# A change to a kernel

A Trainium2 kernel in Tile. Each change is traced through the code before it is run; then its result is given, and at the end why.

## The inputs

From the reference program:

~~~python
D_MODEL = 1024
BATCH = 1
SEQ = 256
DEPTH = 1
MEM_LEN = 256
SSD_HEADS = 16
SSD_HEAD_DIM = 64
SSD_INNER = SSD_HEADS * SSD_HEAD_DIM
SSD_GROUPS = 4
SSD_STATE = 128
SSD_CONV = 4
SSD_CHUNK = 128
SSD_XBC = SSD_INNER + 2 * SSD_GROUPS * SSD_STATE
ATT_HEADS = 16
ATT_HEAD_DIM = 64
ATT_WIDTH = ATT_HEADS * ATT_HEAD_DIM
KV_RANK = 256
IDX_HEADS = 16
IDX_DIM = 64
TOPK_MAX = 256
Q_BLOCK = 128
MEM_HEADS = 4
MEM_HEAD_DIM = D_MODEL // MEM_HEADS
D_FF = 2816
ALPHA = (2.0 * DEPTH) ** 0.25
BETA = (8.0 * DEPTH) ** -0.25
LN_EPS = 1e-5
RMS_EPS = 1e-6
IN_SPLITS = (D_MODEL, D_MODEL, SSD_INNER, SSD_XBC, SSD_HEADS,
             ATT_WIDTH, KV_RANK, IDX_HEADS * IDX_DIM, IDX_DIM, IDX_HEADS)
D_IN = 2 * D_MODEL + SSD_INNER + SSD_XBC + SSD_HEADS + ATT_WIDTH + KV_RANK + IDX_HEADS * IDX_DIM + IDX_DIM + IDX_HEADS
_first_inputs = first_inputs
_narrow_inputs = first_inputs
DEPTH_2 = 2
CHUNK = 64
N_A_LAYERS = DEPTH_2 // 2
N_B_LAYERS = DEPTH_2 - N_A_LAYERS
TOP_K = 2
def setup_inputs(seed=0):
    out = dict(first_inputs(seed))
    for name, value in second_inputs(seed + 1).items():
        if name != "x":
            out[name + "_2"] = value
    for name, value in third_inputs(seed + 2).items():
        if name != "x":
            out[name + "_3"] = value
    return out
def setup_inputs(seed=0):
    import zlib
    import numpy as np
    out = dict(_drawn_inputs(seed))
    spreads = {}
    factors = {'q_norm_a_3': 8.0,
     'k_norm_a_3': 8.0,
     'q_norm_b_3': 8.0,
     'k_norm_cmp_3': 8.0,
     'k_norm_sel_3': 8.0,
     'k_norm_win_3': 8.0,
     'cmp_pos_k_3': 8.0,
     'cmp_pos_v_3': 6.624}
    for name, (base, spread) in spreads.items():
        noise = np.random.default_rng([zlib.crc32(name.encode()), seed]).standard_normal(out[name].shape)
        drawn = base * np.exp(spread * noise) if base else spread * noise
        out[name] = jnp.asarray(drawn.astype(out[name].dtype))
    for name, factor in factors.items():
        out[name] = (out[name] * factor).astype(out[name].dtype)
    return out
~~~

## The kernel

This version passes the check below. Parts that the changes do not touch are left out, as marked.

~~~python
import math
from contextlib import ExitStack
from functools import partial
import numpy as np
import concourse.bass as bass
import concourse.tile as tile
from concourse import mybir
F32 = mybir.dt.float32
F32R = mybir.dt.float32r
I32 = mybir.dt.int32
U8 = mybir.dt.uint8
AF = mybir.ActivationFunctionType
OP = mybir.AluOpType
AX = mybir.AxisListType
PSUM = bass.MemoryType.PSUM
S = 256
D = 1024
NEG = -1e30
class K:
    def __init__(self, tc, ctx, inp):
        self.tc, self.nc, self.inp = tc, tc.nc, inp
        pool = lambda name, bufs, **kw: ctx.enter_context(tc.tile_pool(name=name, bufs=bufs, **kw))
        self.raw = pool("raw", 4)
        self.wh = pool("wh", 4)
        self.wl = pool("wl", 4)
        self.big = pool("big", 12)
        self.work = pool("work", 1)
        self.small = pool("small", 3)
        self.const = pool("const", 1)
        self.mm = pool("mm", 3, space=PSUM)
        self.ps = pool("ps", 5, space=PSUM)
# ... lines 32 to 38 stand in the diff
            t = self.const.tile(list(src.shape), F32, name="c_" + name)
            if queue is not None:
                queue.dma_start(t, src)
            else:
                self.load(t, src)
            self.consts[name] = t
        return self.consts[name]
    def u8(self, dtype=F32, name="u8"):
# ... lines 47 to 53 left out
    def w(self, kb, shape=None, dtype=F32, name="w"):
        t = self.work.tile([128, 256 * kb], dtype, name=name, tag=f"w{kb}", bufs={1: 7, 2: 4, 4: 5}[kb])
        if shape is None or len(shape) == 1:
            return t if shape is None else t[:, :shape[0]]
        names = "abcd"[:len(shape)]
        return t[:, :int(np.prod(shape))].rearrange(f"p ({' '.join(names)}) -> p {' '.join(names)}", **dict(zip(names, shape)))
    def bcast(self, src, n, name):
        t = self.w(1 if n <= 256 else 4, [n], F32, name)
        self.load(t, bass.AP(tensor=src.tensor, offset=src.offset, ap=[[0, 128], [1, n]]))
        return t
    def load(self, dst, src):
        if self.mark is None:
            self.nc.sync.dma_start(dst, src)
        else:
            with self.tc.issue_after(self.mark.ins):
                self.nc.sync.dma_start(dst, src)
    def split(self, H, L, src):
        self.nc.scalar.copy(H, src)
        self.nc.vector.tensor_tensor(L, src, H, op=OP.subtract)
# ... lines 73 to 78 stand in the diff
        for c0, m in segs:
            if callable(w):
                self.mark = w(rv[:, :, o:o + m], k0, g, c0, m)
            else:
# ... lines 83 to 97 stand in the diff
            f()
    def evacuate(self, todo):
        self.flush()
        self.pend = [f for f in [f() for f in todo] if callable(f)]
    @staticmethod
    def extent(blk):
        return (blk[0][0], sum(m for _, m in blk)) if isinstance(blk, list) else blk
    def linear(self, xs, w, cols, evac, tiles=2, rows=128):
        nc = self.nc
        kn = len(xs)
        for blk in cols:
            segs = blk if isinstance(blk, list) else [blk]
            n = sum(m for _, m in segs)
            sub = [(c, min(512, n - c)) for c in range(0, n, 512)]
            acc = [[self.mm.tile([128, 512], F32, name="mm") for _ in sub] for _ in range(tiles)]
            step = 8 if n <= 256 else min(4, 2048 // n)
            group = 8 if tiles == 2 else step
            starts = [0] + list(range(kn % group or group, kn, group))
            for k0, k1 in zip(starts, starts[1:] + [kn]):
                g = k1 - k0
                ws = []
                for j in range(0, g, step):
                    ws += self.weights(w, k0 + j, min(step, g - j), blk)
                for t in range(tiles):
                    for j in range(g):
                        h, l = (v[:, t, :rows] for v in xs[k0 + j])
                        first, last = k0 + j == 0, k0 + j == kn - 1
                        wh, wl = ws[j]
                        for i, (c, m) in enumerate(sub):
                            p = acc[t][i][:rows, :m]
                            nc.tensor.matmul(p, h, wh[:, c:c + m], start=first, stop=False)
                            nc.tensor.matmul(p, h, wl[:, c:c + m], start=False, stop=False)
                        for i, (c, m) in enumerate(sub):
                            nc.tensor.matmul(acc[t][i][:rows, :m], l, wh[:, c:c + m], start=False, stop=last)
            col = lambda i: segs[i][0] if len(segs) == len(sub) else segs[0][0] + sub[i][0]
            self.evacuate([partial(evac, t, col(i), sub[i][1], acc[t][i][:rows, :sub[i][1]]) for t in range(tiles) for i in range(len(sub))])
    def linear_t(self, xs, w, cols, evac, pairs=False):
        nc = self.nc
        kn = len(xs)
        for blk in cols:
            c0, n = self.extent(blk)
            m = n // 128
            acc = [self.mm.tile([128, 2, 256], F32, name="mm") for _ in range((m + 1) // 2)]
            for k0 in range(0, kn, 4):
                g = min(4, kn - k0)
                ws = self.weights(w, k0, g, blk)
                for i in range(m):
                    s = slice(i * 128, i * 128 + 128)
                    o = acc[i // 2][:, i % 2].rearrange("p (t n) -> p t n", t=2)
                    for j in range(g):
                        h, l = xs[k0 + j]
                        k = k0 + j
                        wh, wl = ws[j]
                        first = k == 0 and i % 2 == 0
                        nc.tensor.matmul(o, wh[:, s], h, start=first, stop=False, skip_group_check=True)
                        nc.tensor.matmul(o, wh[:, s], l, start=False, stop=False, skip_group_check=True)
                        nc.tensor.matmul(o, wl[:, s], h, start=False, stop=(k == kn - 1), skip_group_check=True)
            if pairs:
                self.evacuate([partial(evac, c0 + i * 256, acc[i]) for i in range(m // 2)])
            else:
                self.evacuate([partial(evac, c0 + i * 128, acc[i // 2][:, i % 2]) for i in range(m)])
# ... lines 159 to 161 left out
    def transpose_split(self, src, t, out, c0, n, pool=None):
        nc = self.nc
        ident = self.const_in("ident")
        for c in range(0, n, 4):
            m = min(4, n - c)
            p = (pool or self.ps).tile([128, 4, 128], F32, name="ps" if pool is None else "mm")
            for j in range(m):
                nc.tensor.transpose(p[:, j], src[:, (c + j) * 128:(c + j + 1) * 128], ident)
            a = c0 + c
            H, L = out
            self.split(H[:, t, a:a + m], L[:, t, a:a + m], p[:, :m])
    def split_tokens(self, x, n=8, pool=None):
        out = [(self.operand("xh"), self.operand("xl")) for _ in range((n + 7) // 8)]
        for t in range(2):
            for i, o in enumerate(out):
                m = min(8, n - 8 * i)
                self.transpose_split(x[:, t, i * 1024:i * 1024 + m * 128], t, o, 0, m, pool)
        return self.pairs(out, n)
# ... lines 180 to 182 left out
    def rstd(self, out, var, eps, scale=1.0):
        nc = self.nc
        r, n = var.shape
        v = self.small.tile([128, n], F32, name=f"var{n}")[:r]
        if scale == 1.0:
            nc.vector.tensor_scalar(v, var, eps, None, op0=OP.add)
        else:
            nc.vector.tensor_scalar(v, var, scale, eps, op0=OP.mult, op1=OP.add)
        nc.gpsimd.tensor_tensor(out, v, self.mhalf[:r].to_broadcast([r, n]) if n > 1 else self.mhalf[:r], op=OP.pow)
    def setup(self):
# ... lines 193 to 197 left out
        one = self.const.tile([128, 1], F32, name="ones")
        self.nc.gpsimd.memset(one, 1.0)
        self.ones = one.to_broadcast([128, 128])
        self.nc.scalar.copy(self.small.tile([128, 1], F32, name="first"), one)
# ... lines 202 to 206 left out
    def normalize(self, r, stats, eps, gb, out):
        nc = self.nc
        g, b = gb
        mv = self.small.tile([128, 2], F32, name="mv")
        nc.vector.bn_aggr(mv, stats)
        rs = self.small.tile([128, 1], F32, name="rs")
        self.rstd(rs, mv[:, 1:2], eps)
        for c in range(0, D, 512):
            o = slice(c, c + 512)
            nc.vector.scalar_tensor_tensor(r[:, o], r[:, o], mv[:, 0:1], g[:, o], op0=OP.subtract, op1=OP.mult)
            nc.vector.scalar_tensor_tensor(out[:, o], r[:, o], rs, b[:, o], op0=OP.mult, op1=OP.add)
# ... lines 218 to 229 left out
    def ffn(self, xs, w_in, w_out, hidden, make):
        nc = self.nc
        n = hidden // 128
        tiles = [(self.operand("hh"), self.operand("hl")) for _ in range((n + 7) // 8)]
        for c0 in range(0, hidden, 512):
            w = min(512, hidden - c0)
            sg = self.w(4, [2, 512], name="sg")
            def gate(t, c, m, p):
# ... lines 238 to 256 left out
    def silu(self, out, x, n, scale=None, half=0.5):
        nc = self.nc
        t = self.work.tile([128, 512], F32, name="tanh", bufs=2)[:, :n]
        nc.scalar.activation(t, x, AF.Tanh, scale=half)
# ... lines 261 to 267 left out
        nc.scalar.activation(out, x, AF.Tanh, scale=half)
# ... lines 269 to 288 left out
def attend64(k, t, q, key, addend, value, finish, more=None):
# ... lines 290 to 325 left out
def dsa(k, xs, sm, w_in, kv_norm_w, w_uk, w_uv):
# ... lines 327 to 347 left out
    for t in range(2):
        c = sm[:, t, 16:272]
        junk = k.w(1, name="junk")
        ss = k.small.tile([128, 1], F32, name="ss")
        nc.vector.scalar_tensor_tensor(junk, c, 1.0, c, op0=OP.mult, op1=OP.mult, accum_out=ss)
        rs = k.small.tile([128, 1], F32, name="rs")
        k.rstd(rs, ss, 1e-6, 1.0 / 256)
        nc.vector.scalar_tensor_tensor(c, c, rs, kvw, op0=OP.mult, op1=OP.mult)
# ... lines 356 to 379 left out
    later = k.const_in("spos")
# ... lines 381 to 445 left out
def ssd(k, sm, xc, sz, dt_bias, a_log, d_skip, norm_w):
    nc = k.nc
    ident, tri = k.const_in("ident"), k.const_in("tri")
    small = lambda name, shape=(2, 16): k.small.tile([128] + list(shape), F32, name=name, bufs=1)
    dtb, al, ds = small("dtb", (16,)), small("al", (16,)), small("ds", (16,))
    for t, src in ((dtb, dt_bias), (al, a_log), (ds, d_skip)):
        k.load(t, bass.AP(tensor=src.tensor, offset=src.offset, ap=[[0, 128], [1, 16]]))
    raw = small("raw")
# ... lines 454 to 532 left out
    nw = k.bcast(norm_w, D, "nw")
    for t in range(2):
        ss = k.small.tile([128, 4], F32, name="ss4")
        rs = k.small.tile([128, 4], F32, name="rs4")
        for g in range(4):
            o = slice(g * 256, g * 256 + 256)
            nc.vector.tensor_tensor(y[:, t, o], y[:, t, o], sz[:, t, o], op=OP.mult)
            junk = k.w(1, name="junk")
# ... lines 541 to 589 left out
        p = k.mm.tile([128, 2, 256], F32, name="mm")
# ... lines 591 to 609 left out
def hybrid_layer(k, x, a):
# ... lines 611 to 613 left out
    norm = lambda n: k.layer_norm_params(w(n + "_g"), w(n + "_b"))
# ... lines 615 to 618 left out
    xs = k.split_tokens(x1)
    w_in = w("w_in")
# ... lines 621 to 644 left out
    mv = k.tok("mv")
# ... lines 646 to 652 left out
    x3 = k.tok("x3")
    memory_xattn(k, k.split_tokens(x2), mkt, mv, w("w_mq"), w("w_mo"), k.residual_norm(x2, alpha, 1e-5, norm("ln3"), x3),
                 lambda: values(1536, 2048))
    x4 = k.tok("x4")
# ... lines 657 to 659 left out
def retention(k, xs, w_in, w_out, evac):
# ... lines 661 to 677 left out
    k.linear_t(xs, w_in, blocks(0, 1024), rotate(q), pairs=True)
    k.linear_t(xs, w_in, blocks(1024, 2048), rotate(kk), pairs=True)
# ... lines 680 to 689 left out
    def gated(t, c, n, g):
# ... lines 691 to 699 left out
        mv = k.small.tile([128, 2], F32, name="mv")
        rs = k.small.tile([128, 1], F32, name="rs")
        nc.vector.bn_stats(s, p)
        nc.vector.bn_aggr(mv, s)
        k.rstd(rs, mv[:, 1:2], 1e-5)
        y = k.w(2, [512], F32, "ry")
        nc.vector.tensor_scalar(y, p, mv[:, 0:1], rs, op0=OP.subtract, op1=OP.mult)
        nc.vector.tensor_tensor(y, y, sg, op=OP.mult)
        return lambda: k.transpose_split(y, t, ys[h // 2], h % 2 * 4, 4)
    k.linear(xs, w_in, blocks(4096, 6144), gated)
    k.flush()
    k.linear(k.pairs(ys, 16), w_out, blocks(0, 1024), evac)
def stick_breaking(k, xs, w_kv, w_q, w_out, evac):
    nc = k.nc
    rtri, sneg = (k.load_rows(k.inp["c_" + n], 1, n) for n in ("nrtri", "sneg"))
    spos = k.const_in("spos")
    kt, qt, v = k.act8(F32, "sk"), k.act8(F32, "sq"), k.tok("sv")
    values = lambda c0, c1: k.linear(xs, w_kv, blocks(c0, c1), lambda t, c, n, p: nc.scalar.copy(v[:, t, c - 1024:c - 1024 + n], p))
# ... lines 718 to 720 left out
    def evac_q(c, p):
        last[:] = [nc.scalar.activation(qt[:, c // 128], p, AF.Copy, scale=0.125)]
# ... lines 723 to 726 left out
    s0, s1 = slice(0, 128), slice(128, 256)
    es = [k.u8(F32, "sbe")[:, :4 * 384].rearrange("p (h n) -> p h n", n=384) for _ in range(4)]
    for h in range(16):
        o = slice(64 * (h % 2), 64 * (h % 2) + 64)
# ... lines 731 to 738 left out
        nc.scalar.activation(a, a, AF.Exp, scale=-1.0)
# ... lines 740 to 742 left out
        nc.vector.tensor_tensor(d, d, spos[:, None, :].to_broadcast([128, 2, 128]), op=OP.mult)
# ... lines 744 to 746 left out
        nc.vector.tensor_tensor(e[:, 128:384].rearrange("p (m n) -> p m n", m=2), p[:, 128:384].rearrange("p (m n) -> p m n", m=2),
                                sneg[:, None, :].to_broadcast([128, 2, 128]), op=OP.add)
# ... lines 749 to 751 left out
    for h0 in range(0, 16, 4):
        po = k.ps.tile([128, 2, 256], F32, name="ps")
        for h in range(h0, h0 + 4):
            o = slice(64 * (h % 2), 64 * (h % 2) + 64)
            e = es[h // 4][:, h % 4]
            po_h = po[o, (h - h0) // 2]
            hv = slice(h * 64, h * 64 + 64)
# ... lines 759 to 761 left out
        c = slice(h0 // 2, h0 // 2 + 2)
        k.split(ys[0][0][:, :, c], ys[0][1][:, :, c], po.rearrange("p c (t n) -> p t c n", t=2))
    k.linear(k.pairs(ys, 8), w_out, blocks(0, 1024), evac)
CAP = 96
CAPS = [96] * 5 + [64] * 3
PAIRS = [(0, 5), (1, 6), (2, 7), (3, 4)]
LEAD = 4
def expert(k, pool, xg, o, cap, w_in, w_out, hidden, evac, first=None, midway=None):
# ... lines 770 to 773 left out
    hs = [k.u8(F32, "eh")[:, :16 * cap].rearrange("p (c t) -> p c t", c=16) for _ in range(2)]
# ... lines 775 to 778 left out
    def accumulators():
        name = "mm" if pool is k.mm else "ps"
        return [pool.tile([128, 512], F32, name=name) for _ in range(groups)]
# ... lines 782 to 784 left out
        for c in range(m):
            nc.tensor.transpose(p[:, c], h[0:64, c * 128:c * 128 + 128], ident[0:64, 0:64])
        dst = hidden_units(c0 // 128, 2 * m)[:, :, g * 32:g * 32 + 32].rearrange("p (s c) t -> p c s t", s=2)
        nc.vector.tensor_copy(dst, p.rearrange("p c (s t) -> p c s t", s=2))
    pend = []
    def flush():
        for f in pend:
            f()
# ... lines 793 to 799 stand in the diff
    for c0 in starts:
        w = min(1024, hidden - c0)
        sub = w // 2
        acc = accumulators()
        per = 1024 // w
        for c in range(0, 8, per):
            raw = piece().rearrange("p (k g n) -> p k g n", k=per, g=2)
            for i in range(per):
                src = w_in[(c + i) * 128:(c + i) * 128 + 128].rearrange("p (g n) -> p g n", g=2)[:, :, c0:c0 + w]
                k.mark = nc.sync.dma_start(raw[:, i], src)
            for g in range(groups):
                for i in range(per):
                    for j in range(4):
                        nc.tensor.matmul(acc[g][32 * j:32 * j + 32, :sub], xg[:, c + i, o + 32 * g:o + 32 * g + 32],
                                         raw[:, i, j // 2, j % 2 * sub:j % 2 * sub + sub], start=(c + i == 0), stop=(c + i == 7),
                                         tile_position=(0, 32 * j), skip_group_check=True)
            if c + per == 2:
                flush()
            if c + per == 8:
                for g in range(groups):
                    h = k.wl.tile([128, 1024], F32, name="wl")[:, :512]
                    nc.scalar.activation(h[64:128, :sub], acc[g][0:64, :sub], AF.Silu)
                    nc.vector.tensor_tensor(h[0:64, :sub], h[64:128, :sub], acc[g][64:128, :sub], op=OP.mult)
                    pend.append(partial(turn, g, h, c0, sub))
# ... lines 824 to 827 left out
    for i in range(0, n, 2):
        raw = piece().rearrange("p (g n) -> p g n", g=2)
        k.mark = nc.sync.dma_start(raw, w_out[i * 128:i * 128 + 256].rearrange("(g p) n -> p g n", p=128))
        for g in range(groups):
            for j in range(4):
                c = i + j // 2
                nc.tensor.matmul(acc[g][32 * j:32 * j + 32], hidden_units(c)[:, 0, 32 * g:32 * g + 32],
                                 raw[:, j // 2, j % 2 * 512:j % 2 * 512 + 512], start=(i == 0), stop=(i == n - 2),
# ... lines 836 to 843 left out
def moe(k, x, xs, w_router, w_in, w_out, y, before_rest):
# ... lines 845 to 847 left out
    iota = k.load_rows(k.inp["c_iota"], 1, "iota")
    low = k.load_rows(k.inp["c_low"], 1, "low")
    hidden = w_out.shape[1]
    small = lambda name, shape=(2, 8), dtype=F32: k.small.tile([128] + list(shape), dtype, name=name, bufs=1)
    wr = k.w(1, [8, 8], F32, "wr")
    k.load(wr, w_router.rearrange("(c p) e -> p c e", p=128))
    wrh, wrl = k.w(1, [8, 8], F32R, "wrh"), k.w(1, [8, 8], F32R, "wrl")
    k.split(wrh, wrl, wr)
# ... lines 856 to 869 left out
    sel, gate = small("sel"), small("gate")
    a, b = k.w(1, [2, 8, 8], F32, "cmp"), k.w(1, [2, 8, 8], F32, "cmp")
    others = lg[:, :, None, :].to_broadcast([128, 2, 8, 8])
    own = lg[:, :, :, None].to_broadcast([128, 2, 8, 8])
    nc.vector.tensor_tensor(a, others, own, op=OP.is_gt)
    nc.vector.tensor_tensor(b, others, own, op=OP.is_equal)
    nc.vector.tensor_tensor(b, b, low.rearrange("p (a b) -> p a b", a=8)[:, None].to_broadcast([128, 2, 8, 8]), op=OP.mult)
# ... lines 877 to 881 left out
    nc.vector.tensor_tensor(gate, lg, mx[:, :, None].to_broadcast([128, 2, 8]), op=OP.subtract)
    nc.scalar.activation(gate, gate, AF.Exp)
    nc.vector.tensor_tensor(gate, gate, sel, op=OP.mult)
    nc.vector.tensor_reduce(ss, gate, axis=AX.X, op=OP.add)
    nc.vector.reciprocal(ss, ss)
    nc.vector.tensor_tensor(gate, gate, ss[:, :, None].to_broadcast([128, 2, 8]), op=OP.mult)
# ... lines 888 to 891 left out
    slot = small("slot")
    nc.vector.scalar_tensor_tensor(slot, sel, -1e4, p[:, 0:16].rearrange("p (t e) -> p t e", t=2), op0=OP.mult, op1=OP.add)
    nc.vector.tensor_scalar(slot, slot, 9999.0, None, op0=OP.add)
# ... lines 895 to 898 left out
    rows = lambda v: v[:, :, None].to_broadcast([128, 8, 8])
    cols = lambda v: v[:, None, :].to_broadcast([128, 8, 8])
# ... lines 901 to 905 left out
    nc.vector.tensor_tensor(a[:, 0], cols(length), rows(length), op=OP.is_gt)
    nc.vector.tensor_tensor(b[:, 0], cols(length), rows(length), op=OP.is_equal)
# ... lines 908 to 910 left out
    at = k.w(1, [8, 8], F32, "at")
    nc.vector.tensor_tensor(at, cols(rank), rows(eight), op=OP.is_equal)
    def ordered(name, v):
        a, out = square(), small(name)
        for t in range(2):
            nc.vector.tensor_tensor(a[:, t], at, cols(v[:, t]), op=OP.mult)
        nc.vector.tensor_reduce(out, a, axis=AX.X, op=OP.add)
        return out
    slots, gates = ordered("slots", slot), ordered("gates", gate)
    a = square()
    nc.vector.tensor_tensor(a[:, 0], at, cols(eight), op=OP.mult)
    number = small("number", (8,), I32)
    with nc.allow_low_precision("small whole numbers"):
        nc.vector.tensor_reduce(number, a[:, 0], axis=AX.X, op=OP.add)
    caps, beyond, over = small("caps", (8,)), small("beyond", (8,)), small("over", (1,))
    for i, cap in enumerate(CAPS):
        if i == 0:
            nc.vector.tensor_scalar(caps, at[:, 0], float(cap), None, op0=OP.mult)
        else:
# ... lines 930 to 940 stand in the diff
    def pick(P, o, cap, col, off):
        for t in range(2):
            nc.vector.tensor_scalar(P[:, t, o:o + cap], iota[:, off:off + cap], col(t), None, op0=OP.is_equal)
    def gather(P, n):
        xg = k.u8(F32, "xg")[:, :8 * n].rearrange("p (c n) -> p c n", c=8)
        for c in range(0, 8, 2):
            p = k.ps.tile([128, 2, 256], F32, name="ps")
            for j in range(2):
                for i in range(2):
                    for t in range(2):
                        nc.tensor.matmul(p[:, j, :n], xt[i][:, t, (c + j) * 128:(c + j) * 128 + 128], P[:, t, :n],
                                         start=(i + j + t == 0), stop=(i + t == 2), skip_group_check=True)
            nc.scalar.copy(xg[:, c:c + 2], p[:, :, :n])
        return xg
    def back(P, o, cap):
        pt = k.w(1, [2, 128], F32R, "pback")
        p = k.ps.tile([128, 2, 128], F32, name="ps")
        for t in range(2):
            nc.tensor.transpose(p[:cap, t], P[:, t, o:o + cap].bitcast(F32), ident)
        nc.any.tensor_copy(pt[:cap], p[:cap])
        return pt
    def dense(P, w):
        def first(h):
            sg = k.w(4, [2, 512], F32, "sg")
            parts = [k.w(4, [2, 512], F32R, n) for n in ("dh", "dl")]
            def gate(t, c, m, p):
                nc.scalar.activation(sg[:, t], p, AF.Silu)
            def up(t, c, m, p):
                nc.vector.tensor_tensor(sg[:, t], sg[:, t], p, op=OP.mult)
                k.split(parts[0][:, t], parts[1][:, t], sg[:, t])
            k.linear(xs, w, [(0, 512)], gate)
            k.linear(xs, w, [(hidden, 512)], up)
            p = k.ps.tile([128, 4, CAP], F32, name="ps")
            for c in range(4):
                for i in range(2):
                    for t in range(2):
                        nc.tensor.matmul(p[:, c], parts[i][:, t, c * 128:c * 128 + 128], P[:, t, 0:CAP],
                                         start=(c + i + t == 0), stop=(i + t == 2), skip_group_check=True)
            nc.scalar.copy(h[:, 0:4], p)
        return first
    stats = small("mstats", (2, 2, 6))
    def run(pool, xg, o, cap, wi, wo, pt, g, last, first=None, midway=None):
        made = []
        def evac(i, p):
            if not made:
                made.append(k.w(4, [2, 512], F32, "res"))
            res = made[0]
            odd = k.wh.tile([128, 1024], F32, name="wh")[:, :512]
            nc.scalar.copy(odd[:64], p[64:128])
            for c in range(2):
                nc.vector.tensor_tensor(res[32 * i:32 * i + 32, c], odd[32 * c:32 * c + 32], p[32 * c:32 * c + 32], op=OP.add)
        yield from expert(k, pool, xg, o, cap, wi, wo, hidden, evac, first, midway)
        f = [v.tile([128, 1024], F32R, name=m).rearrange("p (c n) -> p c n", c=2) for v, m in ((k.wh, "wh"), (k.wl, "wl"))]
        k.split(f[0][:cap], f[1][:cap], made[0][:cap])
        for c in range(2):
            for t in range(2):
                q = k.ps.tile([128, 512], F32, name="ps")
                for i in range(2):
                    nc.tensor.matmul(q, pt[:cap, t], f[i][:cap, c], start=(i == 0), stop=(i == 1))
                o = slice(c * 512, c * 512 + 512)
                nc.vector.scalar_tensor_tensor(y[:, t, o], q, g(t), y[:, t, o], op0=OP.mult, op1=OP.add)
                if last:
                    nc.vector.bn_stats(stats[:, t, c], y[:, t, o])
    def pair(two):
        P = k.w(2, [2, sum(CAPS[r] for r in two)], F32R, "P")
        o = 0
        pts = []
        for r in two:
            pick(P, o, CAPS[r], lambda t: slots[:, t, r:r + 1], 0)
            pts.append(back(P, o, CAPS[r]))
            o += CAPS[r]
        return P, gather(P, o), pts
    def numbered(r):
        with tc.issue_after(k.mark.ins):
            e = nc.values_load(number[0:1, r:r + 1], engines=[mybir.EngineType.SP], min_val=0, max_val=7)
# ... lines 1016 to 1023 stand in the diff
        for i, r in enumerate(two):
# ... lines 1025 to 1052 stand in the diff
    nc = k.nc
    w = lambda n: a[n + "_2"]
    alpha = 4.0 ** 0.25
    norm = lambda n, i: k.layer_norm_params(w(n + "_g")[i], w(n + "_b")[i])
    x1 = k.tok("x1")
    retention(k, k.split_tokens(x), w("ret_w_in")[0], w("ret_w_out")[0], k.residual_norm(x, alpha, 1e-5, norm("ln_mix", 0), x1))
    x2 = k.tok("x2")
    k.ffn(k.split_tokens(x1), w("ffn_w_in")[0], w("ffn_w_out")[0], 2816,
          lambda: k.residual_norm(x1, alpha, 1e-5, norm("ln_ffn", 0), x2))
    x3 = k.tok("x3")
    stick_breaking(k, k.split_tokens(x2), w("sb_w_kv"), w("sb_w_q")[0], w("sb_w_out")[0],
                   k.residual_norm(x2, alpha, 1e-5, norm("ln_mix", 1), x3))
    y = k.tok("moe_y")
# ... lines 1066 to 1079 stand in the diff
    tab = k.small.tile([33, 16], F32, name="rel", bufs=1)
    nc.gpsimd.memset(tab, 1.0)
    k.load(tab[:32], rel_bias)
    hot = k.w(2, [384], F32, "hot")
    k.load(hot[:33], k.inp["c_buckets"])
    p = k.ps.tile([128, 512], F32, name="ps")
    nc.tensor.matmul(p[:16, :384], tab, hot[:33], start=True, stop=True)
    row = k.w(2, [384], F32, "brow")
    nc.vector.tensor_copy(row[:16], p[:16, :384])
    dram = nc.dram_tensor("bias_rows", [128, 16, 384], F32, kind="Internal").ap()
    nc.scalar.dma_start(dram.rearrange("p h n -> h p n"), row[:16, None, :].to_broadcast([16, 128, 384]))
    return dram
def windows(k, kv2, pc):
# ... lines 1093 to 1097 left out
    parts = k.w(4, [2, 16, 32], F32R, "wins")
    k.split(parts[:, 0], parts[:, 1], win.rearrange("p m g c -> p m (g c)"))
    return [(parts[:, 0, m:m + 1], parts[:, 1, m:m + 1]) for m in range(16)]
def compress(k, xs, w1, w2):
    nc = k.nc
    hid = k.w(1, name="hid")
    k.linear(xs, w1, [(0, 256)], lambda t, c, n, p: nc.scalar.activation(hid[:32], p, AF.Gelu_apprx_tanh), tiles=1, rows=32)
# ... lines 1105 to 1112 left out
def third_params(k, a):
    nc = k.nc
    w = lambda n: a[n + "_3"][0]
    gr = k.w(1, [2, 64], F32, "gr")
    for i, n in enumerate(("q_norm_a", "k_norm_a", "q_norm_b", "k_norm_sel", "k_norm_win")):
        k.load(gr[i:i + 1], bass.AP(tensor=w(n).tensor, offset=w(n).offset, ap=[[0, 1], [0, 2], [1, 64]]))
    p = k.ps.tile([128, 512], F32, name="ps")
    nc.tensor.transpose(p[:, :5], gr[:5].rearrange("p a b -> p (a b)"), k.const_in("ident")[:5, :5])
    gains = k.small.tile([128, 5], F32, name="gains", bufs=1)
    nc.vector.tensor_copy(gains, p[:, :5])
    for i in (0, 2):
        nc.vector.tensor_scalar(gains[:, i:i + 1], gains[:, i:i + 1], 0.125, None, op0=OP.mult)
    pos = []
    for n in ("cmp_pos_k", "cmp_pos_v"):
        pr = k.w(1, [128], F32, "pr")
        k.load(pr[:16], w(n).rearrange("(m l) d -> m (l d)", l=2))
        p = k.ps.tile([128, 512], F32, name="ps")
        nc.tensor.transpose(p[:, :16], pr[:16], k.const_in("ident")[:16, :16])
# ... lines 1131 to 1144 stand in the diff
    return each, (k.pairs([parts], 8),) + tuple([v[:, t:t + 1] for t in range(2)] for v in (rs, half))
def third_block(k, x, a, rows, params, entry, out):
    nc = k.nc
    w = lambda n: a[n + "_3"][0]
    ident = k.const_in("ident")
    w_in = w("w_in")
    gains, pos = params
    xs, rms, hrms = entry
    def inv_norm(t, p, n):
        sq = k.w(2, [n, 64], F32, "sq")
        nc.scalar.activation(sq, p.rearrange("p (h d) -> p h d", d=64), AF.Square, scale=rms[t])
        ss, rs = k.small.tile([128, n], F32, name=f"hss{n}"), k.small.tile([128, n], F32, name=f"hrs{n}")
        nc.vector.tensor_reduce(ss, sq, axis=AX.X, op=OP.add)
        k.rstd(rs, ss, 1e-6, 1.0 / 64)
        return rs
    def to_features(n, dst, t, gain):
        p = k.ps.tile([128, 4, 128], F32, name="ps")
        m = n.shape[-1] // 128
        for j in range(m):
            nc.tensor.transpose(p[:, j], n[:, j * 128:j * 128 + 128], ident)
        nc.scalar.activation(dst[:, :, t * 128:t * 128 + 128], p[:, :m], AF.Copy, scale=gain)
    def normed(dst, gain):
        def evac(t, c, m, p):
            n = k.w(2, [512], F32, "hn")
            nc.scalar.activation(n, p, AF.Copy, scale=rms[t])
            rs = inv_norm(t, p, 8)
            def rest():
                v = n.rearrange("p (h d) -> p h d", d=64)
                nc.vector.tensor_tensor(v, v, rs[:, :, None].to_broadcast([128, 8, 64]), op=OP.mult)
# ... lines 1174 to 1179 left out
    gb = k.small.tile([128, 2, 24], F32, name="gb", bufs=1)
    def twice(t, p, o, dst, gain=None):
        rs = inv_norm(t, p[:, o:o + 128], 2) if gain is not None else None
        n = k.w(1, [2, 2, 64], F32, "tw")
        nc.vector.tensor_scalar(n, p[:, o:o + 128].rearrange("p (g d) -> p g d", g=2)[:, :, None, :].to_broadcast([128, 2, 2, 64]),
                                rms[t], None, op0=OP.mult)
        def features():
            for g in range(2):
                nc.vector.tensor_scalar(n[:, g], n[:, g], rs[:, g:g + 1], None, op0=OP.mult)
# ... lines 1189 to 1198 left out
        return both if gain is None else features
    def mixed(t, c, n, p):
        if c == 2560:
            todo = [twice(t, p, i * 128, kv2[:, i]) for i in range(2)] + [twice(t, p, 256, qkb[:, 4:6], gains[:, 3:4])]
            nc.scalar.activation(vt[:, t, 512:640], p[:, 384:512], AF.Copy, scale=rms[t])
            return lambda: [f() for f in todo]
        else:
            todo = twice(t, p, 0, qkb[:, 6:8], gains[:, 4:5])
# ... lines 1207 to 1213 stand in the diff
    bias = [k.act8(F32, f"bias{j}") for j in range(2)]
    for j in range(2):
        k.load(bias[j], bass.AP(tensor=rows.tensor, offset=rows.offset + 127 + 8 * 384 * j, ap=[[16 * 384 - 1, 128], [384, 8], [1, 256]]))
    ht, w2 = compress(k, wins[0], w("cmp_w1_k"), w("cmp_w2_k"))
    p = k.ps.tile([128, 512], F32, name="ps")
    for c in range(2):
        nc.tensor.matmul(p[:32, :64], ht[:, c], w2[:, c], start=(c == 0), stop=(c == 1))
    gc = k.w(1, [64], F32, "gc")
    k.load(gc, bass.AP(tensor=w("k_norm_cmp").tensor, offset=w("k_norm_cmp").offset, ap=[[0, 128], [1, 64]]))
    kn = k.w(1, [2, 64], F32, "kn")
    ss, rs = k.small.tile([128, 1], F32, name="ss"), k.small.tile([128, 1], F32, name="rs")
    nc.vector.tensor_copy(kn[:32, 0], p[:32, :64])
    nc.vector.scalar_tensor_tensor(kn[:32, 1], kn[:32, 0], 1.0, kn[:32, 0], op0=OP.mult, op1=OP.mult, accum_out=ss[:32])
    k.rstd(rs[:32], ss[:32], 1e-6, 1.0 / 64)
    for j in (1, 0):
        nc.vector.scalar_tensor_tensor(kn[:32, j], kn[:32, 0], rs[:32], gc[:32], op0=OP.mult, op1=OP.mult)
    p = k.ps.tile([128, 512], F32, name="ps")
    nc.tensor.transpose(p[:, :32], kn[:32].rearrange("p a b -> p (a b)"), ident[:32, :32])
    kct = k.small.tile([128, 2, 16], F32, name="kct", bufs=1)
    nc.vector.tensor_copy(kct.rearrange("p a b -> p (a b)"), p[:, :32])
    k.linear(xs, w_in, [(0, 512)], normed(qka[:, 0:4], gains[:, 0:1]))
    k.linear(xs, w_in, [(512, 512)], normed(qka[:, 4:8], gains[:, 1:2]))
    zs = k.tok("zs")
    k.linear(xs, w_in, [(1536, 512)], lambda t, c, n, p: k.silu(zs[:, t, 0:512], p, 512, rms[t], hrms[t]))
# ... lines 1238 to 1248 left out
    k.sigmoid(gb, gb)
    y = k.tok("y")
    k.claim(nc, y)
    valid = k.load_rows(k.inp["c_cvalid"], 1, "cvalid")
    for t in range(2):
        ts = slice(t * 128, t * 128 + 128)
        yb = y[:, t, 512:1024].rearrange("p (h d) -> p h d", h=8)
        gate = gb[:, t].rearrange("p (h c) -> p h c", c=3)
        pp = [k.ps.tile([128, 4, 16], F32, name="ps") for _ in range(2)]
        for h_ in range(8):
            o = slice(64 * (h_ % 2), 64 * (h_ % 2) + 64)
# ... lines 1260 to 1262 left out
        ok = valid[:, t * 32:t * 32 + 15][:, None, :].to_broadcast([128, 8, 15])
        no = valid[:, t * 32 + 16:t * 32 + 31][:, None, :].to_broadcast([128, 4, 15])
# ... lines 1265 to 1269 left out
        nc.vector.tensor_tensor(sc, sc, mx[:, :, None].to_broadcast([128, 8, 15]), op=OP.subtract)
# ... lines 1271 to 1274 left out
        nc.vector.tensor_tensor(sums, sums, gate[:, :, 0], op=OP.mult)
# ... lines 1276 to 1284 left out
        nc.vector.tensor_tensor(yb, p.rearrange("p g (h d) -> p (g h) d", d=64), sums[:, :, None].to_broadcast([128, 8, 64]), op=OP.mult)
    for t in range(2):
# ... lines 1287 to 1289 left out
        gate = gb[:, t].rearrange("p (h c) -> p h c", c=3)
        add = lambda j: lambda h: bias[j][:, h, 256 - ns:]
        def finish_a(po, ri):
            nc.vector.tensor_tensor(ya, po, ri[:, :, None].to_broadcast([128, 8, 64]), op=OP.mult)
        def finish_b(c):
            def finish(po, ri):
                nc.vector.tensor_tensor(ri, ri, gate[:, :, c], op=OP.mult)
                u = k.w(2, [8, 64], F32, "ob")
                nc.vector.tensor_tensor(u, po, ri[:, :, None].to_broadcast([128, 8, 64]), op=OP.mult)
                nc.vector.tensor_tensor(yb, yb, u, op=OP.add)
            return finish
        half = lambda h_: slice(64 * (h_ % 2), 64 * (h_ % 2) + 64)
# ... lines 1302 to 1305 left out
    k.linear(xs, w_in, [(3352, 512)], lambda t, c, n, p: k.silu(zs[:, t, 512:1024], p, 512, rms[t], hrms[t]))
    gm = [k.tok("gm") for _ in range(2)]
# ... lines 1308 to 1359 left out
def build(tc, a, out):
    with ExitStack() as ctx:
# ... lines 1362 to 1368 left out
        x, params, entry = second_block(k, x, a)
# ... lines 1370 to 1382 left out
~~~

## The check

Each version is built for the chip and then run in the instruction-level simulator with its race detector on. The run must end, and the outputs must be finite and agree with the reference within bounds. A version can fail by a data race, a semaphore race, a deadlock, NaN or inf, wrong values, a read of memory that it has not written, or a refusal by the build. The simulator fills memory that was never written with NaN and refuses most reads of bytes that still belong to an earlier tile. Tile gives a tile its slot at its first write; tiles of one tag take their slots in the order in which the code first writes them, while other ready work may be reordered; a deadlock over slots is found when the kernel is built.

## Change 1, to the kernel above

~~~diff
--- before.py
+++ after.py
@@ -32,7 +32,8 @@
         self.consts = {}
         self.mark = None
         self.pend = []
-        self.pieces = 0
+        self.pieces, self.rooms = 0, 4
+        self.ready = {}
     def const_in(self, name, queue=None):
         if name not in self.consts:
             src = self.inp["c_" + name]
@@ -73,6 +74,24 @@
     def weights(self, w, k0, g, cols):
         segs = cols if isinstance(cols, list) else [cols]
         n = sum(m for _, m in segs)
+        raw = self.ready.pop((k0, str(cols)), None)
+        if raw is None:
+            raw = self.fetch(w, k0, g, cols)
+        out = []
+        per = 4 if n <= 256 else 2 if n <= 512 else 1
+        for j in range(0, g, per):
+            m = min(per, g - j)
+            H = self.wh.tile([128, 1024], F32R, name="wh")
+            L = self.wl.tile([128, 1024], F32R, name="wl")
+            self.split(H[:, :m * n], L[:, :m * n], raw[:, j * n:(j + m) * n])
+            out += [(H[:, i * n:(i + 1) * n], L[:, i * n:(i + 1) * n]) for i in range(m)]
+        return out
+    def ahead(self, w, cols):
+        for k0 in range(0, 8, 4):
+            self.ready[k0, str(cols)] = self.fetch(w, k0, 4, cols)
+    def fetch(self, w, k0, g, cols):
+        segs = cols if isinstance(cols, list) else [cols]
+        n = sum(m for _, m in segs)
         raw = self.raw.tile([128, 2048], F32, name="wr")
         rv = raw[:, :g * n].rearrange("p (g n) -> p g n", g=g)
         o = 0
@@ -83,15 +102,7 @@
                 src = w[k0 * 128:(k0 + g) * 128, c0:c0 + m].rearrange("(g p) n -> p g n", p=128)
                 self.mark = self.nc.sync.dma_start(rv[:, :, o:o + m], src)
             o += m
-        out = []
-        per = 4 if n <= 256 else 2 if n <= 512 else 1
-        for j in range(0, g, per):
-            m = min(per, g - j)
-            H = self.wh.tile([128, 1024], F32R, name="wh")
-            L = self.wl.tile([128, 1024], F32R, name="wl")
-            self.split(H[:, :m * n], L[:, :m * n], raw[:, j * n:(j + m) * n])
-            out += [(H[:, i * n:(i + 1) * n], L[:, i * n:(i + 1) * n]) for i in range(m)]
-        return out
+        return raw
     def flush(self):
         todo, self.pend = self.pend, []
         for f in todo:
@@ -793,7 +804,7 @@
         pend.clear()
     def piece():
         k.pieces += 1
-        if k.pieces % 7 < 4:
+        if k.pieces % 7 < k.rooms:
             return k.raw.tile([128, 2048], F32, name="wr")
         return k.u8(F32, "wr")
     starts = list(range(512 if first else 0, hidden, 1024))
@@ -930,11 +941,13 @@
             nc.vector.scalar_tensor_tensor(caps, at[:, i], float(cap), caps, op0=OP.mult, op1=OP.add)
     nc.vector.tensor_tensor(beyond, cnt, caps, op=OP.subtract)
     nc.vector.tensor_reduce(over, beyond, axis=AX.X, op=OP.max)
-    more = small("more", (2,), I32)
-    for i in range(2):
-        nc.vector.tensor_scalar(more[:, i:i + 1], over, CAP * i + 0.5, 8.0, op0=OP.is_gt, op1=OP.mult)
-    late = small("late")
-    nc.vector.tensor_tensor(late, slot, caps[:, None, :].to_broadcast([128, 2, 8]), op=OP.subtract)
+    more, far = small("more", (1,), I32), small("far", (1,))
+    nc.vector.tensor_scalar(far, over, CAP + 0.5, 8.0, op0=OP.is_gt, op1=OP.mult)
+    nc.vector.tensor_scalar(over, over, 0.5, 8.0, op0=OP.is_gt, op1=OP.mult)
+    nc.vector.tensor_tensor(more, over, far, op=OP.add)
+    late = small("late", (2, 2, 8))
+    nc.vector.tensor_tensor(late[:, :, 0], slot, caps[:, None, :].to_broadcast([128, 2, 8]), op=OP.subtract)
+    nc.vector.tensor_scalar(late[:, :, 1], late[:, :, 0], float(CAP), None, op0=OP.subtract)
     xt = [k.u8(F32R, n).rearrange("p (t d) -> p t d", t=2) for n in ("xth", "xtl")]
     for t in range(2):
         k.split(xt[0][:, t], xt[1][:, t], x[:, t])
@@ -1016,8 +1029,12 @@
         return [w[bass.ds(e, 1)].rearrange("e d h -> (e d) h") for w in (w_in, w_out)]
     made = [pair(PAIRS[0])]
     weights = [(w_in[0], w_out[0])]
+    loops = []
     def prepare(n):
-        made.append(pair(PAIRS[n]))
+        if n < 4:
+            made.append(pair(PAIRS[n]))
+        else:
+            loops.append(nc.values_load(more[0:1, 0:1], min_val=0, max_val=16))
     for n, two in enumerate(PAIRS):
         P, xg, pts = made[n]
         going = []
@@ -1025,28 +1042,28 @@
             wi, wo = (w_in[0], w_out[0]) if r == 0 else numbered(r)
             going.append(run((k.mm, k.ps)[i], xg, CAPS[two[0]] * i, CAPS[r], wi, wo, pts[i],
                              partial(lambda r, t: gates[:, t, r:r + 1], r), r == PAIRS[-1][1],
-                             dense(P, wi) if r == 0 else None, partial(prepare, n + 1) if i and n < 3 else None))
+                             dense(P, wi) if r == 0 else None, partial(prepare, n + 1) if i else None))
             for _ in range(0 if i else LEAD):
                 next(going[0])
         done = object()
         while going:
             going = [g for g in reversed(going) if next(g, done) is not done][::-1]
     before_rest()
-    for r in range(2):
-        k.mark = None
-        n = nc.values_load(more[0:1, r:r + 1], min_val=0, max_val=8)
-        with tc.For_i(0, n, 1) as e:
-            one = k.small.tile([128, 8], F32, name="one")
-            nc.sync.dma_start(one, k.inp["c_ident"][bass.ds(e, 1), 0:8].to_broadcast([128, 8]))
-            col, junk = k.small.tile([128, 2, 2], F32, name="ecol"), k.small.tile([128, 8], F32, name="ejunk")
-            for t in range(2):
-                for i, m in enumerate((late, gate)):
-                    nc.vector.scalar_tensor_tensor(junk, m[:, t], 1.0, one, op0=OP.mult, op1=OP.mult, accum_out=col[:, t, i:i + 1])
-            P = k.w(2, [2, 2 * CAP], F32R, "P")
-            pick(P, 0, CAP, lambda t: col[:, t, 0:1], CAP * r)
-            for _ in run(k.mm, gather(P, CAP), 0, CAP, w_in[bass.ds(e, 1)].rearrange("e d h -> (e d) h"), w_out[bass.ds(e, 1)].rearrange("e d h -> (e d) h"),
-                back(P, 0, CAP), lambda t: col[:, t, 1:2], True):
-                pass
+    k.mark = None
+    k.rooms = 0
+    with tc.For_i(0, loops[0], 1) as e:
+        one = k.small.tile([128, 2, 8], F32, name="one", bufs=1)
+        nc.sync.dma_start(one, k.inp["c_ident"][bass.ds(e, 1), 0:16].rearrange("o (r e) -> o r e", r=2).to_broadcast([128, 2, 8]))
+        col, junk = k.small.tile([128, 2, 2], F32, name="ecol", bufs=1), k.small.tile([128, 2, 8], F32, name="ejunk", bufs=1)
+        for t in range(2):
+            for i, m in enumerate((late[:, t], gate[:, t, None, :].to_broadcast([128, 2, 8]))):
+                nc.vector.scalar_tensor_tensor(junk, m, 1.0, one, op0=OP.mult, op1=OP.mult, accum_out=col[:, t, i:i + 1])
+        wi, wo = (w[bass.ds(e % 8, 1)].rearrange("e d h -> (e d) h") for w in (w_in, w_out))
+        P = k.w(2, [2, 2 * CAP], F32R, "P")
+        pick(P, 0, CAP, lambda t: col[:, t, 0:1], 0)
+        for _ in run(k.mm, gather(P, CAP), 0, CAP, wi, wo, back(P, 0, CAP), lambda t: col[:, t, 1:2], True):
+            pass
+    k.rooms = 4
     k.mark = None
     return stats
 def second_block(k, x, a):
@@ -1066,14 +1083,24 @@
     for t in range(2):
         nc.scalar.mul(y[:, t], x3[:, t], alpha)
     later = []
-    stats = moe(k, x3, k.split_tokens(x3), w("moe_w_router")[0], w("moe_w_in")[0], w("moe_w_out")[0], y,
-        lambda: later.extend((norm("ln_ffn", 1), third_params(k, a))))
-    gb, (nw, *params) = later
+    def before_rest():
+        g, b = norm("ln_ffn", 1)
+        nw, *params = third_params(k, a)
+        gw, bw = nw, k.w(4, name="bw")
+        nc.gpsimd.tensor_tensor(bw, b, nw, op=OP.mult)
+        nc.gpsimd.tensor_tensor(gw, g, nw, op=OP.mult)
+        k.ahead(a["w_in_3"][0], THIRD_FIRST)
+        later.extend(((g, b), (gw, bw), params))
+    stats = moe(k, x3, k.split_tokens(x3), w("moe_w_router")[0], w("moe_w_in")[0], w("moe_w_out")[0], y, before_rest)
+    gb, gw, params = later
     x4 = k.tok("x4")
-    each, entry = third_entry(k, x4, nw)
+    each, entry = third_entry(k, x4)
     for t in range(2):
-        k.normalize(y[:, t], stats[:, t], 1e-5, gb, x4[:, t])
-        each(t)
+        mv = k.small.tile([128, 2], F32, name="mv")
+        nc.vector.bn_aggr(mv, stats[:, t])
+        rs = k.small.tile([128, 1], F32, name="rs")
+        k.rstd(rs, mv[:, 1:2], 1e-5)
+        each(t, y[:, t], mv[:, 0:1], rs, gw, gb)
     return x4, params, entry
 def bias_rows(k, rel_bias):
     nc = k.nc
@@ -1131,14 +1158,20 @@
         pos.append(k.small.tile([128, 16], F32, name=n, bufs=1))
         nc.vector.tensor_copy(pos[-1], p[:, :16])
     return k.bcast(w("norm_w"), D, "nw"), gains, pos
-def third_entry(k, x, nw):
+THIRD_FIRST = (2560, 512)
+def third_entry(k, x):
     nc = k.nc
     h = k.tok("h")
     parts = (k.operand("xh"), k.operand("xl"))
     ss, rs, half = (k.small.tile([128, 2], F32, name=n, bufs=1) for n in ("xss", "xrs", "xhalf"))
-    def each(t):
-        nc.vector.tensor_tensor(h[:, t], x[:, t], nw, op=OP.mult)
-        k.transpose_split(h[:, t], t, parts, 0, 8)
+    def each(t, y, mean, scale, gw, gb):
+        for (g, b), out in ((gw, h[:, t]), (gb, x[:, t])):
+            for c in range(0, D, 512):
+                o = slice(c, c + 512)
+                nc.vector.scalar_tensor_tensor(out[:, o], y[:, o], mean, g[:, o], op0=OP.subtract, op1=OP.mult)
+                nc.vector.scalar_tensor_tensor(out[:, o], out[:, o], scale, b[:, o], op0=OP.mult, op1=OP.add)
+            if g is gw[0]:
+                k.transpose_split(h[:, t], t, parts, 0, 8)
         nc.scalar.activation(h[:, t], x[:, t], AF.Square, accum_out=ss[:, t:t + 1])
         k.rstd(rs[:, t:t + 1], ss[:, t:t + 1], 1e-6, 1.0 / D)
         nc.gpsimd.tensor_scalar(half[:, t:t + 1], rs[:, t:t + 1], 0.5, None, op0=OP.mult)
@@ -1207,7 +1240,7 @@
             nc.scalar.activation(vt[:, t, 640:768], p[:, 128:256], AF.Copy, scale=rms[t])
             nc.vector.tensor_scalar(gb[:, t], p[:, 256:280], rms[t], None, op0=OP.mult)
             return todo
-    k.linear(xs, w_in, [(2560, 512), (3072, 280)], mixed)
+    k.linear(xs, w_in, [THIRD_FIRST, (3072, 280)], mixed)
     k.linear(xs, w_in, [(2048, 512)], normed(qkb[:, 0:4], gains[:, 2:3]))
     wins = [windows(k, kv2[:, i], pos[i]) for i in range(2)]
     k.linear(xs, w_in, [(1024, 512)], lambda t, c, n, p: nc.scalar.activation(vt[:, t, 0:512], p, AF.Copy, scale=rms[t]))
~~~

### Trace

1. The hunks, in order.
- `__init__`: adds `rooms = 4` and the dictionary `ready`.
- `weights` is cut into `fetch` (DMA into a `raw` tile, tag "wr", 4 slots) and the split; `ahead` stores two fetched tiles.
- `piece`: compares with `k.rooms`.
- Routing: `more` becomes one I32 count, `far` is new, `over` is overwritten, `late` becomes [128,2,2,8].
- `prepare(4)` loads `more` into registers during the last pair.
- Two `For_i` loops of up to 8 trips become one of up to 16, with `rooms = 0`; `one` and `ejunk` are [128,2,8]; `e % 8` picks the expert.
- `before_rest`: GpSimd products `bw`, `gw` (tag w4, 5 slots), then `ahead`.
- `third_entry.each` forms `h` and `x` from `y`.
- The first `linear` of `third_block` uses `THIRD_FIRST`.

2. Prefetch keys. `ahead` stores (0,"(2560, 512)") and (4,"(2560, 512)"), g=4 each, 4×512 = 2048 columns, a full tile. In `linear`, n=512 gives step = min(4, 2048//512) = 4, group 8, kn=8, starts [0]; `weights` is called with k0 = 0 and 4 and `blk` = (2560, 512). Both keys match. Could another call pop them with a different weight? The key omits `w`, but between `ahead` and `third_block` only the loop and `each` are printed, and neither calls `weights`: the loop's `run` has `first=None`. Lines 1370 to 1382 are left out. In `fetch`, `self.mark` is set as before, and `k.mark = None` follows `before_rest()`.

3. Slots of tag "wr" in `raw`. Two of four slots are held across the loop. With `k.rooms = 0`, `k.pieces % 7 < 0` is never true, so every piece inside the loop comes from `k.u8` in `big` (12 slots). Does `big` run out? Live there: `xt` (2), `xg`, `hs` (2), `y`, the pieces; `xs` and `x3` have their last printed readers before the loop. That is about 6 held if `tok` draws on `big`; the bodies of `u8`, `tok` and `operand` are left out. A piece is read only by the matmuls right after its DMA, so it frees its slot without needing a later piece. One free slot would be enough for progress. After the loop, `third_block` consumes the two prefetched tiles first, and the (3072, 280) fetches have two further slots.

4. Tag w4, 5 slots. Live across the loop: `g`, `b` (if `layer_norm_params` uses `bcast`; left out), `nw` = `gw`, and `bw`. That is 4, against 3 before. Inside the loop `run` takes one "res" tile: 5 of 5. Is a second w4 tile needed in the body? `dense` is not used there, `P` is w2, `pback` is w1, `odd` and `f` are in `wh`/`wl`. The printed body needs one. Before the loop: the last pair (3,4) holds two "res" tiles; then g, b, nw fill the tag, and `bw` must wait for a "res". Each "res" is released by `k.split(f[0][:cap], f[1][:cap], made[0][:cap])`, which is written earlier and depends on nothing in `before_rest`. The wait ends; no cycle forms. After the loop the four are released once `each(1, ...)` has read them.

5. The GpSimd products. All operands are SBUF fp32 [128,1024]: `k.w(4, name="bw")` with no shape returns the whole tile. `bw = b*nw` reads `nw` before `gw = g*nw` overwrites it in place; the code order is the needed one, and Tile records the read-then-write pair. `nw` has no later reader under its old meaning, since `third_entry` lost the argument.

6. The count. Old: round 0 runs 8 trips if over > 0.5, round 1 if over > 96.5. New: `far` = 8 if over > 96.5, read from `over` before the next line replaces `over` by 8 or 0. `more` = 0, 8 or 16, inside `max_val=16`. Is the I32 output legal? This is a VectorE `tensor_tensor` add of two fp32 SBUF [128,1] tiles at partition 0, exact for these values. The kernel wraps the I32 `tensor_reduce` in `allow_low_precision`; the new line is elementwise and accumulates nothing. The Trainium skill does not say how the builder treats it, so this stays a small open risk.

7. `values_load` moved. `partial(prepare, n + 1) if i else None` now passes `prepare(4)` for n=3, i=1. The call of `midway` sits in left-out lines 824 to 827; its result is visible for n<3 through `made[n]`. The generators run to the end in `while going`, so `loops[0]` exists before `For_i`. `more` is written by the routing code earlier, has `bufs=1` and is never rewritten. The register value must survive two more stretches of code; `numbered(4)` loads its own value for SP, before `run` starts.

8. Loop trips. `one` is row e of the identity, columns 0:16, as [r, e]. Trip 0: one[0,0]=1, so col[:,t,0] = late[t,0,0] = slot − cap of expert 0, weights 0 % 8 = 0. Trip 7: expert 7, round 0. Trip 8: one[1,0]=1, col = slot − cap − 96, expert 0. Trip 15: one[1,7], expert 7. `pick` with offset 0 compares iota j with slot − cap − 96, equal to the old iota 96 + j against slot − cap. The gate is broadcast over r, so the one-hot selects gate[t, e % 8]. `late[:, :, 0]` is [128,2,8] with `slot`'s shape; both rounds are written before the loop. Unselected tokens carry about 9999 and match no iota column. `junk` is fully written each time; single buffers only serialise. The row index stays at or under 15 of 128, and `e % 8` bounds the dynamic slice to 0..7.

9. `each`. `h` = ((y − mean)·g·nw)·rs + b·nw = x·nw, the old product up to rounding. `y` is no longer overwritten, so the second pass forms `x` from intact data. `mean` and `rs` are both fp32 [128,1] pointer scalars. `g is gw[0]` holds only on the first pass, where the transposes run. The `Square` then overwrites `h[:, t]` after TensorE has read it, an edge that Tile draws from the tile history. `stats` is written by the last pair's `bn_stats` (r == 4) even at zero trips. `mv` and `rs` rotate through 3 slots with two uses.

10. Space. `far` and the larger `late` add under 100 bytes; `one`, `ecol` and `ejunk` drop from 3 buffers to 1. No PSUM tag changes.

11. Weighing. No printed line gives a race, an unwritten read or a wrong index. The riskiest new access is the read of the two prefetched "wr" tiles after the dynamic loop, closed by `k.rooms = 0`, which keeps the body off that tag. The w4 tag is exactly full (step 4) but sufficient on the printed lines. Remaining risks lie in the builder: a slot deadlock from a left-out allocation, or a refusal of the I32 add or `e % 8`. The forecast is a pass.

Verdict before the run: it passes the check (chance of passing: 70 in 100).

### Result

The version passed the check. It also gave the right result on a Trainium2 chip.

## Why change 1 passed

A near version deadlocked:

~~~text
DeadlockException: Deadlock detected!
Tile wr_17690 (needed by I-17574, BassTileLoopBlock from kernel.py::1053) is waiting for a slot of tag 'wr' (without tag= or offset=, a tile's tag is its name) of pool 'raw' (bufs=4); only 2 of that tag's slots are held (by wr_17566, wr_17572), but this control-flow block can't start until as many are free as its body uses.
If the tiles on a line above must be live at the same time, raise bufs= for their tag or give some of them another tag.
  line 1411, in kernel: with tile.TileContext(nc) as tc:
~~~

From that version to this one (the hunks that bear on the fault; 3 others are left out):

~~~diff
--- before.py
+++ after.py
@@ -33,5 +33,5 @@
         self.mark = None
         self.pend = []
-        self.pieces = 0
+        self.pieces, self.rooms = 0, 4
         self.ready = {}
     def const_in(self, name, queue=None):
@@ -808,5 +805,5 @@
     def piece():
         k.pieces += 1
-        if k.pieces % 7 < 4:
+        if k.pieces % 7 < k.rooms:
             return k.raw.tile([128, 2048], F32, name="wr")
         return k.u8(F32, "wr")
@@ -1051,17 +1051,18 @@
     before_rest()
     k.mark = None
+    k.rooms = 0
     with tc.For_i(0, loops[0], 1) as e:
-        one = k.small.tile([128, 8], F32, name="one")
-        nc.sync.dma_start(one, k.inp["c_ident"][bass.ds(e, 1), 0:8].to_broadcast([128, 8]))
-        col, junk = k.small.tile([128, 2, 2], F32, name="ecol"), k.small.tile([128, 8], F32, name="ejunk")
+        one = k.small.tile([128, 2, 8], F32, name="one", bufs=1)
+        nc.sync.dma_start(one, k.inp["c_ident"][bass.ds(e, 1), 0:16].rearrange("o (r e) -> o r e", r=2).to_broadcast([128, 2, 8]))
+        col, junk = k.small.tile([128, 2, 2], F32, name="ecol", bufs=1), k.small.tile([128, 2, 8], F32, name="ejunk", bufs=1)
         for t in range(2):
-            for i, m in enumerate((late, gate)):
-                nc.vector.scalar_tensor_tensor(junk, m[:, t], 1.0, one, op0=OP.mult, op1=OP.mult, accum_out=col[:, t, i:i + 1])
-        wi, wo = (w[bass.ds(e, 1)].rearrange("e d h -> (e d) h") for w in (w_in, w_out))
-        for r in range(2):
-            P = k.w(2, [2, 2 * CAP], F32R, "P")
-            pick(P, 0, CAP, lambda t: col[:, t, 0:1], CAP * r)
-            for _ in run(k.mm, gather(P, CAP), 0, CAP, wi, wo, back(P, 0, CAP), lambda t: col[:, t, 1:2], True):
-                pass
+            for i, m in enumerate((late[:, t], gate[:, t, None, :].to_broadcast([128, 2, 8]))):
+                nc.vector.scalar_tensor_tensor(junk, m, 1.0, one, op0=OP.mult, op1=OP.mult, accum_out=col[:, t, i:i + 1])
+        wi, wo = (w[bass.ds(e % 8, 1)].rearrange("e d h -> (e d) h") for w in (w_in, w_out))
+        P = k.w(2, [2, 2 * CAP], F32R, "P")
+        pick(P, 0, CAP, lambda t: col[:, t, 0:1], 0)
+        for _ in run(k.mm, gather(P, CAP), 0, CAP, wi, wo, back(P, 0, CAP), lambda t: col[:, t, 1:2], True):
+            pass
+    k.rooms = 4
     k.mark = None
     return stats
~~~

The weakest place is tag "wr" of pool `raw`, which has 4 slots. `k.ahead(a["w_in_3"][0], THIRD_FIRST)` fills two tiles before the `For_i` loop, and their readers stand in `third_block`, after the loop. So 4 − 2 = 2 slots stay free.

The deciding rule comes from the message. A control-flow block "can't start until as many are free as its body uses".

In the near version `piece` tests `k.pieces % 7 < 4` inside the loop too, so the body draws "wr" tiles from `raw`. The message shows wr_17690, which the loop block needs, waiting for a slot while wr_17566 and wr_17572, likely the two tiles from `ahead`, hold theirs. They are released only after the loop, so it cannot start.

Here `piece` tests `k.pieces % 7 < k.rooms`, and `k.rooms = 0` precedes `For_i`. A remainder is never below 0, so every piece in the body comes from `k.u8`; `k.rooms = 4` follows the loop. The kernel before the change had `% 7 < 4` in its loops, but it had no `ahead`, so no printed line held a "wr" tile across them.

Reverting only the `rooms` lines is not run.

The trace in hindsight. Step 3 decided it: `k.rooms = 0` keeps the body off "wr".

Step 3 is false in "One free slot would be enough for progress": by the message, a loop block needs as many free slots as its body uses, and 2 free slots of "wr" were too few in the near version. Room in `big` was therefore left unclosed; the build's pass settles it.

Steps 3 and 4 rested on left-out bodies (`u8`, `tok`, `operand`, `layer_norm_params`), and step 7 on the left-out call of `midway`. The result settles the doubts over the w4 tag, the I32 add and `e % 8`: the build accepted all three.

To carry over. When a prefetch holds tiles of a tag across a `For_i` loop, compare the tag's `bufs` minus the held tiles with the slots of that tag the body uses, not with one. Check every helper called in the body for allocations on that tag.
